# A change to a kernel

A Trainium2 kernel in Tile. Each change is traced through the code before it is run; then its result is given, and at the end why.

## The inputs

From the reference program:

~~~python
D_MODEL = 1024
BATCH = 1
SEQ = 512
DEPTH = 1
D_MIX = D_MODEL
SB_HEADS = 8
SB_HEAD_DIM = 64
SB_WIDTH = SB_HEADS * SB_HEAD_DIM
RW_HEADS = 8
RW_HEAD_DIM = 64
RW_WIDTH = RW_HEADS * RW_HEAD_DIM
LORA_W = 64
LORA_A = 64
LORA_G = 128
RW_IN = 3 * RW_WIDTH + LORA_W + LORA_A + LORA_G
SB_IN = 3 * SB_WIDTH
N_IN = SB_IN + RW_IN
Q_BLOCK = 128
N_GROUPS = 4
EXPERTS_PER_GROUP = 8
N_EXPERTS = N_GROUPS * EXPERTS_PER_GROUP
TOP_K_IN_GROUP = 2
D_EXPERT = 256
RMS_EPS = 1e-6
GN_EPS = 64e-5
HEAD_DIM = 64
A_Q_HEADS = 8
A_KV_HEADS = 2
A_WINDOW = 128
B_GROUPS = ((128, 1), (512, 4), (2048, 16))
B_HEADS_PER_GROUP = 8
A_WIDTH = A_Q_HEADS * HEAD_DIM
B_WIDTH = B_HEADS_PER_GROUP * HEAD_DIM
N_BRANCHES = 2
N_BUCKETS = 32
MAX_DISTANCE = 1024
REL_HEADS = A_Q_HEADS + len(B_GROUPS) * B_HEADS_PER_GROUP
IN_WIDTH = sum(PROJ_SIZES)
EPS = 1e-6
NEG_INF = -1e30
_drawn_inputs = setup_inputs
def setup_inputs(seed=0):
    out = dict(first_inputs(seed))
    for name, value in second_inputs(seed + 1).items():
        if name != "x":
            out[name + "_2"] = value
    return out
def setup_inputs(seed=0):
    import zlib
    import numpy as np
    out = dict(_drawn_inputs(seed))
    spreads = {}
    factors = {'sb_out_g': 3.172,
     'rw_w2': 4.104,
     'rw_a0': 3.041,
     'rw_k_k': 3.72,
     'rw_k_a': 4.116,
     'rw_ln_w': 3.579,
     'rw_ln_b': 4.055,
     'router_grp_b': 6.473,
     'router_exp_b': 5.078,
     'final_norm_g': 2.838,
     'norm_gain_2': 8.0,
     'q_norm_a_2': 8.0,
     'k_norm_a_2': 8.0,
     'q_norm_b_2': 8.0,
     'k_norm_b_2': 8.0,
     'sink_a_2': 8.0,
     'b_merge_2': 8.0}
    for name, (base, spread) in spreads.items():
        noise = np.random.default_rng([zlib.crc32(name.encode()), seed]).standard_normal(out[name].shape)
        drawn = base * np.exp(spread * noise) if base else spread * noise
        out[name] = jnp.asarray(drawn.astype(out[name].dtype))
    for name, factor in factors.items():
        out[name] = (out[name] * factor).astype(out[name].dtype)
    return out
~~~

## The kernel

This version passes the check below. Parts that the changes do not touch are left out, as marked.

~~~python
import math
from contextlib import ExitStack
import numpy as np
import concourse.bass as bass
import concourse.tile as tile
from concourse import mybir
from concourse.masks import make_identity
F = mybir.dt.float32
R = mybir.dt.float32r
BF = mybir.dt.bfloat16
I32 = mybir.dt.int32
AF = mybir.ActivationFunctionType
OP = mybir.AluOpType
# ... lines 14 to 16 left out
S, D = 512, 1024
NT = S // 128
KD = D // 128
# ... lines 20 to 32 left out
CST = {}
# ... lines 34 to 38 left out
BIAS = [(128, 128, 384, 1, 1, 0), (64, 64, 256, 1, 1, 512), (64, 0, 128, 4, 1, 896), (64, 0, 128, 4, 4, 1152)]
# ... lines 40 to 42 left out
    for hw, off, width, stride, dil, c0 in BIAS:
# ... lines 44 to 54 left out
ROWS = {}
# ... lines 56 to 62 left out
def make_consts():
    c = np.zeros((128, CST_W), np.float32)
    def put(n, a):
        c0, w = CST[n]
        c[:a.shape[0], c0:c0 + w] = a
# ... lines 68 to 89 left out
    tok = np.stack([np.broadcast_to(128 * np.arange(4)[None, :] - 512, (128, 4)), np.broadcast_to(q[:, None], (128, 4))], 2)
# ... lines 91 to 99 left out
    for n, (_, k) in ROWS.items():
# ... lines 101 to 149 left out
class K:
# ... lines 151 to 161 left out
    def split(self, src, hi, lo, scale=None):
        nc = self.nc
        if scale is None:
            i = nc.scalar.activation(hi, src, AF.Copy)
            j = nc.vector.tensor_tensor(lo, src, hi.bitcast(F), op=OP.subtract)
        else:
            i = nc.scalar.activation(hi, src, AF.Copy, scale=scale)
            j = nc.vector.scalar_tensor_tensor(lo, src, scale, hi.bitcast(F), op0=OP.mult, op1=OP.subtract)
        return i.ins, j.ins
    def mm3(self, out, lh, ll, rh, rl, first, last):
        mm = self.nc.tensor.matmul
        mm(out, lh, rh, start=first, stop=False)
        mm(out, lh, rl, start=False, stop=False)
        mm(out, ll, rh, start=False, stop=last)
# ... lines 176 to 186 left out
        self.DR = self.pool("dram", space=DRAM)
    def consts(self, pool, first, last):
        c0, c1 = CST[first][0], CST[last][0] + CST[last][1]
# ... lines 190 to 196 left out
    def pc(self, n, j):
        r0, k = ROWS[n]
        return self.par[:, r0 + j:r0 + j + 1]
    def pa(self, name="pa"):
        return self.PS.tile([128, 512], F, name=name, tag="pa", bufs=2)
    def pb(self, name="pb"):
        return self.PS.tile([128, 512], F, name=name, tag="pb", bufs=2)
    def p1(self, name, tag):
        return self.PS.tile([128, 512], F, name=name, tag=tag, bufs=1)
    def bias_vectors(self, el):
# ... lines 207 to 210 left out
        self.vec = self.DR.tile([32, NVEC], F, name="vec")
        for c0 in range(0, NVEC, 512):
            n = min(512, NVEC - c0)
            oh = el("oh")
            nc.gpsimd.dma_start(oh[0:33, 0:n], a["buckets"][:, c0:c0 + n])
# ... lines 216 to 218 left out
            nc.scalar.activation(nv[0:32, 0:n], ps[0:32, 0:n], AF.Copy, scale=-1.0)
            nc.gpsimd.dma_start(self.vec[:, c0:c0 + n], nv[0:32, 0:n])
    def rsqrt(self, out, ss, scale, eps):
        nc = self.nc
        nc.vector.tensor_scalar(out, ss, scale, eps, op0=OP.mult, op1=OP.add)
# ... lines 224 to 229 left out
    def phase1(self):
        nc, a = self.nc, self.a
        tt, ts, stt = nc.vector.tensor_tensor, nc.vector.tensor_scalar, nc.vector.scalar_tensor_tensor
# ... lines 233 to 235 left out
        one = lambda name, shape, dt=F, **kw: self.t(P1, name, shape, dt, **kw)
# ... lines 237 to 241 left out
        def wsplit(src, shape, w=None):
            if w is None:
                w = wload(src, shape)
            wh, wl = (one(n, list(shape), R, tag="wx", bufs=4) for n in ("wh", "wl"))
            self.split(w, wh, wl)
            return wh, wl
        def dense(jobs):
            nxt = jobs[0][0]()
            for j, (_, run) in enumerate(jobs):
                cur = nxt
                nxt = jobs[j + 1][0]() if j + 1 < len(jobs) else None
                yield from run(*cur)
        def fm(j, sink):
            def run(wh, wl):
                ps = self.p1("u", ("pw", "so")[j - 2]) if j in (2, 3) else self.pa("u")
                for k in range(KD):
                    self.mm3(ps, wh[:, k, :], wl[:, k, :], xh(k), xl(k), k == 0, k == KD - 1)
                    if k == 3:
                        yield 2.6
                sink(ps)
                yield 2.6
            return lambda: wsplit(a["wi"][j], (128, KD, 128)), run
        PA = self.PA = self.tc.alloc_tile_pool(name="p1a", bufs=1, side="right", reuse_waits="tile")
        a_ = lambda name, shape, dt=F, **kw: self.t(PA, name, shape, dt, **kw)
# ... lines 266 to 269 left out
        vs = self.t(self.RG, "vs", [128, NT, 512], tag="ew4")
        pcd = a_("pcd", [128, 4, NCH])
        nb = [a_("nb", [4, 512], bufs=2) for _ in range(2)]
        PB = self.tc.alloc_tile_pool(name="p1b", bufs=1, side="right", reuse_waits="tile")
        PE = self.tc.alloc_tile_pool(name="p1e", bufs=1, side="right", reuse_waits="tile")
        e_ = lambda name, shape, dt=F, **kw: self.t(PE, name, shape, dt, **kw)
        el = lambda name, shape=(128, 512), dt=F: e_(name, list(shape), dt, tag="el", bufs=EL)
# ... lines 277 to 282 left out
        w0 = wload(a["wi"][0], (128, KD, 128))
        for k in range(1, KD // 2):
            xload(k)
        ps = self.pb("prow")
        nc.tensor.transpose(ps[:, :NROWS], rows, eye[:NROWS, :NROWS])
        par = nc.vector.tensor_copy(self.par, ps[:, :NROWS])
        r0, n = ROWS["shift_mu"]
        ts(self.omu, self.par[:, r0:r0 + n], -1.0, 1.0, op0=OP.mult, op1=OP.add)
        r0, n = ROWS["rw_k_a"]
        omka = a_("omka", [128, n])
        ts(omka, self.par[:, r0:r0 + n], -1.0, 1.0, op0=OP.mult, op1=OP.add)
        ones = el("ones", [128, 128])
        nc.gpsimd.memset(ones, 1.0)
        sa = [el("sa") for _ in range(2)]
        with self.tc.issue_after(par.ins):
            first = wsplit(None, (128, KD, 128), w0)
            for k in range(KD):
                x = xT[k // 4][:, k % 4, :]
                self.tc.keep_in_program_order(nc.scalar.activation(xh(k), x, AF.Copy, scale=self.pc("norm_mix_g", k)))
                stt(xl(k), x, self.pc("norm_mix_g", k), xh(k).bitcast(F), op0=OP.mult, op1=OP.subtract)
# ... lines 303 to 312 left out
        def norm():
# ... lines 314 to 323 left out
            nc.scalar.activation(rsb, rsp, AF.Copy)
# ... lines 325 to 333 left out
        for p in range(4):
            ts(hrk[:, p, :], hind[:, p % 2, :], self.pc("rw_r_k", p), None, op0=OP.mult)
# ... lines 336 to 338 left out
        def lerp(ps, j, out, view=lambda z: z):
# ... lines 340 to 343 left out
            nc.scalar.activation(y, u[:, 1:513], AF.Copy, scale=self.omu[:, j:j + 1])
            stt(out, view(u[:, 0:512]), self.pc("shift_mu", j), view(y), op0=OP.mult, op1=OP.add)
        late_bonus = []
        def rw_dense(hf):
# ... lines 348 to 358 left out
            def key(j):
                def f(ps):
                    p = 2 * hf + j
                    lerp(ps, 4 + p, kt[j])
                    if j == 1:
                        for q in range(2):
                            sq[q] = el("sq")
                            nc.scalar.activation(sq[q], kt[q], AF.Square, scale=self.pc("rw_k_k", 2 * hf + q))
# ... lines 367 to 388 left out
            def elem(p, j):
# ... lines 390 to 395 left out
                nc.scalar.activation(sg, yw, AF.Sigmoid, bias=self.pc("rw_w0", p))
                al = el("al")
                nc.scalar.activation(al, ya, AF.Sigmoid, bias=self.pc("rw_a0", p))
# ... lines 399 to 403 left out
                def decay(sgn):
                    dd = el("dd", [128, NCH, 65])
                    nc.gpsimd.memset(dd[:, :, 0:1], 0.0)
                    nc.scalar.activation(dd[:, :, 1:65], ch(sg), AF.Exp, scale=sgn * CDEC)
# ... lines 408 to 414 left out
                stt(kk, k, self.pc("rw_k_k", p), rnb, op0=OP.mult, op1=OP.mult)
# ... lines 416 to 418 left out
                gt(kk, al, kk, op=OP.mult)
                tt(bk[p][:, :, 0:64], Pi[:, :, 1:65], ch(kk), op=OP.mult)
                nc.scalar.activation(al, al, AF.Identity, scale=self.pc("rw_k_a", p), bias=omka[:, p:p + 1])
                gt(al, al, k, op=OP.mult)
                gt(bk[p][:, :, 64:128], Pi[:, :, 1:65], ch(al), op=OP.mult)
                gt(k, r, al, op=OP.mult)
# ... lines 425 to 429 left out
            late_bonus.append(bonus)
# ... lines 431 to 436 left out
        def rwkv(hf, states=iter(()), gate=iter(())):
            rw_ = lambda name, shape, dt=F, **kw: self.t(PB, name, shape, dt, **kw)
# ... lines 439 to 441 left out
            tiles = {}
# ... lines 443 to 455 left out
            def inverse():
# ... lines 457 to 463 left out
                for b in range(2):
                    bs = slice(32 * b, 32 * b + 32)
# ... lines 466 to 470 left out
                nc.scalar.activation(X8[64:128, 0:1024], X8[0:64, 0:1024], AF.Copy)
# ... lines 472 to 480 left out
                nc.scalar.activation(fv[:, :, 0, :], TT[0:64], AF.Copy)
# ... lines 482 to 486 left out
                tiles["T"] = T2.rearrange("p (a c h) t -> p a c h t", a=2, h=2)
                yield CR[hf][1]
            def front_a(p):
                W = self.t(self.RG, "W", [128, NCH, 2, 128], tag=f"ew{1 + 2 * (p % 2)}")
                tiles[p] = [bk[p], W]
                for c4 in range(2):
# ... lines 493 to 495 left out
                    nc.scalar.activation(bk[p][:, c4 * 4:c4 * 4 + 4, :], ps.rearrange("p (c t) -> p c t", t=128), AF.Copy)
# ... lines 497 to 501 left out
                    nc.scalar.activation(W[0:64, c4 * 4:c4 * 4 + 4, :, 0:64], pqv[0:64], AF.Copy)
                    nc.scalar.activation(W[64:128, c4 * 4:c4 * 4 + 4, :, 64:128], pqv[64:128], AF.Copy)
# ... lines 504 to 509 left out
                for h in range(2):
                    nc.scalar.activation(W[0:64, :, h, 64:128], ps[64 * h:64 * h + 64, :].rearrange("p (c t) -> p c t", t=64), AF.Copy)
                    yield CR[hf][2]
            def front_b(p):
                pp = p % 2
                BK, W = tiles[p]
                T = tiles["T"][:, pp]
# ... lines 517 to 531 left out
                for c4 in range(2):
# ... lines 533 to 537 left out
                    for h in range(2):
# ... lines 539 to 542 left out
                        else:
                            nc.scalar.activation(wv, pv, AF.Copy, scale=-1.0)
# ... lines 545 to 547 left out
                for c in range(NCH):
                    for h in range(2):
                        hs = slice(64 * h, 64 * h + 64)
# ... lines 551 to 554 left out
                for c in range(NCH):
                    for h in range(2):
                        hs = slice(64 * h, 64 * h + 64)
# ... lines 558 to 564 left out
                tiles[p] += [Rt, Mt, bv]
                yield CR[hf][3]
                if p % 2:
                    self.half = hf + 1
            def chain(p):
                pp = p % 2
                BK, W, Rt, Mt, _ = tiles[p]
# ... lines 572 to 574 left out
                for c in range(NCH):
                    if c < NCH - 1:
                        for h in range(2):
                            hs = slice(64 * h, 64 * h + 64)
# ... lines 579 to 582 left out
                    for h in range(2):
                        hs = slice(64 * h, 64 * h + 64)
# ... lines 585 to 589 left out
            def rest(p, po):
                pp = p % 2
                O = dd_("O", [128, NCH, 64])
                nc.scalar.activation(O, po.rearrange("p (c t) -> p c t", t=64), AF.Copy)
# ... lines 594 to 604 left out
                bv = tiles[p][4]
# ... lines 606 to 608 left out
                for c in range(NCH):
                    for h in range(2):
                        hs = slice(64 * h, 64 * h + 64)
                        nc.tensor.matmul(ps[hs, c * 64:(c + 1) * 64], O[hs, c, :], eye[hs, hs], start=True, stop=True)
                y = rw_("zo", [128, 512], bufs=4)
                ts(y, ps, self.pc("rw_ln_w", p), self.pc("rw_ln_b", p), op0=OP.mult, op1=OP.add)
# ... lines 615 to 622 left out
            def whole(p):
                po = yield from chain(p)
                yield from rest(p, po)
            p0, p1 = pr2
            yield from blend((chunks(p0), 1), (states, SW[0]))
            if hf == 0:
                late_bonus.pop()()
            yield from blend((chunks(p1), 1), (gate, SW[1]))
            yield from blend((inverse(), SW[2]), (front_a(p0), SW[3]))
            yield from blend((front_b(p0), SW[4]), (front_a(p1), SW[3]))
            yield from blend((front_b(p1), SW[4]), (whole(p0), SW[5]))
            tails[hf] = p1, chain(p1), rest
        sb_ = lambda name, shape, dt=F, **kw: self.t(SB, name, shape, dt, **kw)
# ... lines 636 to 639 left out
        def vjob(c, kh, st):
            def run(wh, wl):
                if kh == 0:
                    st[c] = [self.pa("v") for _ in range(2)]
                for i in range(NT):
                    ps = st[c][i // 2][:, (i % 2) * 256:(i % 2) * 256 + 256]
                    for k in range(4):
                        t0 = slice(i * 128, (i + 1) * 128)
                        self.mm3(ps, xh(4 * kh + k)[:, t0], xl(4 * kh + k)[:, t0], wh[:, k, :], wl[:, k, :],
                                 kh == 0 and k == 0 and i % 2 == 0, kh == 1 and k == 3 and i % 2 == 1)
                    if i % 2:
                        for m in (i - 1, i) if kh else ():
                            nc.scalar.activation(vs[:, m, c * 256:(c + 1) * 256], st[c][i // 2][:, (m % 2) * 256:(m % 2) * 256 + 256],
                                                 AF.Copy, scale=rs[:, m:m + 1])
                        yield 2.6
            return lambda: wsplit(a["wv"][c, kh], (128, 4, 256)), run
        oT, turn = [None] * 4, []
        def sb(p):
# ... lines 658 to 660 left out
            def s0(i, h):
                N = 128 * (i + 1)
                hs = slice(64 * h, 64 * h + 64)
# ... lines 664 to 666 left out
                nc.scalar.activation(sm[:, 0:N], pz[:, 0:N], AF.Sigmoid, scale=-0.125)
                sp = s2_("sp")
                nc.scalar.activation(sp[:, 0:N], pz[:, 0:N], AF.Sigmoid, scale=0.125)
# ... lines 670 to 678 left out
            def s1(i, h):
# ... lines 680 to 685 left out
                nc.scalar.activation(wt[:, 0:N], pw[:, 0:N], AF.Copy)
                st[i, h] = wt
            def s2(i, h):
# ... lines 689 to 691 left out
                o = slice((2 * i + h) * 64, (2 * i + h) * 64 + 64)
                c0 = (2 * p + h) * 64
                for b in range(i + 1):
                    nc.tensor.matmul(po[:, o], wt[:, b * 128:(b + 1) * 128], vs[:, b, c0:c0 + 64], start=(b == 0), stop=(b == i))
            def fin0():
                on = s2_("on")
                nc.scalar.activation(on, st["o"], AF.Copy)
# ... lines 699 to 706 left out
            def fin1():
# ... lines 708 to 711 left out
                nc.scalar.activation(oT[p], ps, AF.Copy, scale=self.pc("sb_out_g", p))
                self.dump(f"osb{p}", oT[p])
            n = len(inst)
            for j in range(n + 2):
                if j == 2 and turn:
                    turn.pop()()
                if j < n:
                    s0(*inst[j])
                if 0 <= j - 1 < n:
                    s1(*inst[j - 1])
# ... lines 722 to 725 left out
            turn.append(fin1)
# ... lines 727 to 729 left out
        def parts(r):
            for k in range(K0[r], K0[r] + 2):
                self.split(zo[k - 4] if k > 3 else oT[k], oh(2 * r + k - K0[r]), ol(2 * r + k - K0[r]))
        def wo_first():
            nonlocal oh, ol, acc
            oh, ol = self.halves("oh", "ol")
            while self.half < 2:
# ... lines 737 to 742 left out
            yield from dense([wo_rows(r, c) for r in range(2) for c in range(2)])
        def wo_mm(i, r, w):
            ps = self.pa("wo")
            t0 = slice(i * 128, (i + 1) * 128)
            for k in range(2):
                self.mm3(ps, oh(2 * r + k)[:, t0], ol(2 * r + k)[:, t0], w[0][:, k, :], w[1][:, k, :], k == 0, k == 1)
# ... lines 749 to 751 left out
        def wo_rows(r, c):
            def run(*w):
                for i in range(NT):
                    o = acc[i // 2][:, i % 2, c * 512:(c + 1) * 512]
                    tt(o, o, wo_mm(i, r, w), op=OP.add)
                    yield 1.3
            return wo_load(r, c), run
        def wo_last():
            def run(*w0):
                w = [w0, wo_load(3, 1)()]
                late = []
                for i, c in ((0, 0), (1, 0), (0, 1), (1, 1), (2, 0), (2, 1), (3, 0), (3, 1)):
                    o = slice(c * 512, (c + 1) * 512)
                    tt(self.h[:, i, o], acc[i // 2][:, i % 2, o], wo_mm(i, 3, w[c]), op=OP.add)
                    for g in late:
                        next(g, None)
                    if c:
                        late.append(self.route(i, xn[i], one))
                        next(late[-1])
                    yield 1.3
                for g in late:
                    for _ in g:
                        pass
            return wo_load(3, 0), run
        def run(g):
            for _ in g:
                pass
        def mixing():
            yield from rwkv(0)
            po = []
            def states():
                po.append((yield from tails[0][1]))
            def gate():
                p, _, rest = tails[0]
                yield from rest(p, po[0])
            yield from rwkv(1, states(), gate())
            p, c, rest = tails[1]
            z = yield from c
            yield from rest(p, z)
        def filler():
            nonlocal SB, qk
            vst = {}
            yield from dense([vjob(c, kh, vst) for c in range(2) for kh in range(2)])
            yield from dense(rw_dense(1))
# ... lines 796 to 799 left out
            while self.half < 1:
                yield 0.0
            qk = self.t(self.LG, "qk", [128, 4, 512], tag="ew14"), one("qk", [128, 4, 512], tag="rb", bufs=2)
            for p in range(5):
                gens = []
                if p < 4:
                    gens.append((dense([fm(14 + 2 * p + j, sink_qk(2 * p + j)) for j in range(2)]), SW[6]))
                if p:
                    gens.append((sb(p - 1), SW[7]))
                if p == 4:
                    gens.append((wo_first(), SW[8]))
                yield from blend(*gens)
        SB = qk = None
        self.half = 0
        for n, _ in enumerate(dense(rw_dense(0))):
# ... lines 815 to 819 left out
        run(mix(mixing(), fill))
        run(fill)
        turn.pop()()
# ... lines 823 to 830 left out
        for n, _ in enumerate(dense([wo_rows(2, c) for c in range(2)] + [wo_last()])):
            if n == 4:
                self.router_weights()
            if n > 1 and self.nload < 14:
                self.load()
        self.dump("h1", self.h, lambda d: d.rearrange("(i p) f -> p i f", p=128))
        P1.release()
    def experts(self):
        nc, a = self.nc, self.a
        E = self.E = self.tc.alloc_tile_pool(name="p2a", bufs=1, side="right", reuse_waits="tile")
        e_ = lambda name, shape, dt=F: self.t(E, name, shape, dt)
# ... lines 842 to 846 left out
        self.xr = self.DR.tile([512, 1024], F, name="xr")
# ... lines 848 to 855 left out
        r0, _ = ROWS["norm_ffn_g"]
        self.router_weights = lambda: nc.vector.tensor_tensor(rw, rw, self.par[:, r0:r0 + 8, None].to_broadcast([128, 8, 36]), op=OP.mult)
    def ring(self):
        self.LG = self.tc.alloc_tile_pool(name="ringl", bufs=1, reuse_waits="tile")
        self.RG = self.tc.alloc_tile_pool(name="ringr", bufs=1, side="right", reuse_waits="tile")
# ... lines 861 to 873 left out
    def load(self, n=1):
        for _ in range(n):
            m = self.nload
            if m >= 96:
                return
            q, r = m // 6, m % 6
            nm, e = "gud"[r // 2], 2 * q + r % 2
            src, c = {"g": ("exp_w_gate", 8), "u": ("exp_w_up", 8), "d": ("exp_w_down", 2)}[nm]
            w = self.slot([128, c, 2048 // c], F, f"e{nm}{e}")
            self.nc.sync.dma_start(w, self.a[src][0][e].rearrange("(p c) f -> p c f", c=c))
            self.EW[nm, e] = w
# ... lines 885 to 903 left out
    def phase2(self):
# ... lines 905 to 907 left out
        t = lambda name, shape, dt=F, **kw: self.t(P, name, shape, dt, **kw)
        tt, ts, red = nc.vector.tensor_tensor, nc.vector.tensor_scalar, nc.vector.tensor_reduce
        stt = nc.vector.scalar_tensor_tensor
        self.load(16 - self.nload)
# ... lines 912 to 936 left out
        tt(eg, lg, b3(gm, 4), op=OP.subtract)
# ... lines 938 to 952 left out
        tt(e2, m2, m1, op=OP.subtract)
# ... lines 954 to 966 left out
        tok = self.c("tok").rearrange("p (i v) -> p i v", v=2)
        for j in range(2):
            for v in range(2):
                nc.gpsimd.tensor_tensor(meta[:, j, :, :, v, :], Mk[:, j], tok[:, :, v, None, None].to_broadcast([128, NT, 2, 16]), op=OP.mult)
# ... lines 971 to 1012 left out
        tt(ok, self.rest, w, op=OP.mult)
        tt(tmp, Mv, ok[:, :, :, None].to_broadcast([128, 2, NT, 32]), op=OP.mult)
        tt(cmb, tmp[:, 0], tmp[:, 1], op=OP.add)
        self.cmbd = self.DR.tile([32, 512], F, name="cmbd")
# ... lines 1017 to 1036 left out
        with self.tc.issue_after(self.cmb_out):
            self.load(ER - self.nload)
        P = self.tc.alloc_tile_pool(name="p2f", bufs=1, reuse_waits="tile")
        io = self.c("io512")
        def ffn_up(q):
# ... lines 1042 to 1051 left out
            for n, c0 in (("g", 0), ("u", 256)):
                for c in range(8):
                    for k in range(2):
                        es = slice(64 * k, 64 * k + 64)
                        nc.tensor.matmul(ph[es, c0:c0 + 256], xt[:, c, es], EW[n, 2 * q + k][:, c, :], start=(c == 0), stop=(c == 7))
            hm = t("hm", [128, 2, 128], bufs=HB)
            g, u = (ph[:, c0:c0 + 256].rearrange("p (q c) -> p c q", c=2) for c0 in (0, 256))
# ... lines 1059 to 1062 left out
        def ffn_down(q, hm):
# ... lines 1064 to 1067 left out
            nc.scalar.activation(hT, pT[:, 0:256].rearrange("p (c s) -> p c s", c=2), AF.Copy)
            yh = t("yh", [128, 1024], R, bufs=2)
            yl = t("yl", [128, 1024], R, bufs=2)
            for hf in range(2):
                pd = self.p1("pd", "po" if hf else "pst")
                for c in range(2):
                    for k in range(2):
                        es = slice(64 * k, 64 * k + 64)
                        nc.tensor.matmul(pd[es, :], hT[:, c, es], EW["d", 2 * q + k][:, c, hf * 512:(hf + 1) * 512],
                                         start=(c == 0), stop=(c == 1))
                o = slice(hf * 512, (hf + 1) * 512)
                self.split(pd, yh[:, o], yl[:, o], tb[:, q, 1:2])
# ... lines 1080 to 1082 left out
        def combine(ys, after=None):
# ... lines 1084 to 1096 left out
        def ahead():
            e_ = lambda name, dt=F: self.slot([128, 2, D], dt, name, True)
# ... lines 1099 to 1101 left out
            for kh in range(2):
                self.pin = self.split(w[:, 4 * kh:4 * kh + 4, :], hv[0][:, kh], hv[1][:, kh])
# ... lines 1104 to 1109 left out
            self.x2d = self.DR.tile([512, 1024], F, name="x2d")
            self.st3 = self.t(self.E, "st3", [128, 4, NT])
        def last(i):
            if i == 0:
                e_ = lambda name, dt=F: self.slot([128, 2, D], dt, name, True)
                self.junk = [e_("junk") for _ in range(2)]
# ... lines 1116 to 1118 left out
            s0, s1, r0, r = (self.st3[:, k, i:i + 1] for k in range(4))
            nc.scalar.activation(junk, h, AF.Square, accum_out=s0)
            if i == 0:
                nc.gpsimd.tensor_tensor(junk, h, self.fg, op=OP.mult)
                nc.scalar.activation(junk, junk, AF.Square, accum_out=s1)
            else:
                nc.vector.tensor_tensor_reduce(junk, junk, self.fg2, 1.0, 0.0, op0=OP.mult, op1=OP.add, accum_out=s1)
            ts(r, s0, 1e-6 / D, 1e-12, op0=OP.mult, op1=OP.add)
            stt(r, s1, 1.0 / D, r, op0=OP.mult, op1=OP.add)
# ... lines 1128 to 1130 left out
        for q in range(17):
# ... lines 1132 to 1137 left out
            if q:
                with ExitStack() as x:
# ... lines 1140 to 1142 left out
                    ys.append(ffn_down(q - 1, up))
                self.load(6)
# ... lines 1145 to 1150 left out
    def overflow(self):
        nc, a, tc = self.nc, self.a, self.tc
        tt = nc.vector.tensor_tensor
        n = nc.values_load(self.nrest[0:1, 0:1], min_val=0, max_val=1024)
        with tc.If(n > 0):
            P = tc.alloc_tile_pool(name="po", bufs=1, side="right")
            t = lambda name, shape, dt=F, **kw: self.t(P, name, shape, dt, **kw)
            gf = t("gfo", [128, 8])
            nc.sync.dma_start(gf, a["norm_ffn_g"][0].rearrange("(p c) -> p c", c=8))
            for i0 in (0, 2):
                xT = t("xTo", [128, 8, 256])
                for i in range(2):
                    xn = t("xno", [128, 8, 128], tag="W", bufs=2)
                    nc.sync.dma_start(xn.rearrange("p c q -> p (c q)"), self.xr[(i0 + i) * 128:(i0 + i + 1) * 128, :])
                    for c in range(8):
                        ps = self.pb("xTop")
                        nc.tensor.transpose(ps[:, 0:128], xn[:, c, :], self.ident)
                        nc.scalar.activation(xT[:, c, i * 128:(i + 1) * 128], ps[:, 0:128], AF.Copy, scale=gf[:, c:c + 1])
                with tc.For_i(0, 32, 1) as e:
# ... lines 1170 to 1177 left out
                    ph = [self.pa("guo") for _ in range(2)]
# ... lines 1179 to 1185 left out
                    for i in range(2):
                        hm = t("hmo", [128, 2, 128])
                        g, u = (ph[i][:, c0:c0 + 256].rearrange("p (q c) -> p c q", c=2) for c0 in (0, 256))
# ... lines 1189 to 1194 left out
                        nc.scalar.activation(hT[:, i], pT[:, 0:256].rearrange("p (c s) -> p c s", c=2), AF.Copy)
                    wd = [W("exp_w_down", 1, h) for h in range(2)]
                    for i in range(2):
                        for hf in range(2):
# ... lines 1199 to 1201 left out
                            hv = self.h[:, i0 + i, hf * 512:(hf + 1) * 512]
                            nc.vector.scalar_tensor_tensor(hv, pd, cc[:, i0 + i:i0 + i + 1], hv, op0=OP.mult, op1=OP.add)
            P.release()
    def phase3(self):
        nc, a = self.nc, self.a
        tt, ts, red = nc.vector.tensor_tensor, nc.vector.tensor_scalar, nc.vector.tensor_reduce
        P = self.tc.alloc_tile_pool(name="p3", bufs=1, reuse_waits="tile")
        t = lambda name, shape, dt=F, **kw: self.t(P, name, shape, dt, **kw)
        eye = self.ident
        gpar = t("gpar", [128, 2])
        for j, n in enumerate(("q_norm_a_2", "q_norm_b_2")):
            ts(gpar[:, j:j + 1], self.pc(n, 0), -0.125, None, op0=OP.mult)
# ... lines 1214 to 1219 left out
        def load(src, kd=KD):
            w = t("w3", [128, kd, 256], tag="wr", bufs=2)
            nc.sync.dma_start(w, src)
            return w
        ahead = load(a["w2"][1])
        gg = t("gg", [128, KD])
        r0, r1 = ROWS["final_norm_g"][0], ROWS["norm_gain_2"][0]
        tt(gg, self.par[:, r0:r0 + KD], self.par[:, r1:r1 + KD], op=OP.mult)
        ah = t("ah", [128, KD, S], R)
        al = t("al", [128, KD, S], R)
        def turn(k, i0, n):
            ps = self.pb("x3T")
            for j in range(n):
# ... lines 1233 to 1240 stand in the diff
        yT = self.h.rearrange("p i f -> p (i f)").rearrange("p (a b s) -> p a b s", a=2, b=4)
# ... lines 1242 to 1252 stand in the diff
                else:
                    wh, wl = wx("wh3", [128, 4, 256]), wx("wl3", [128, 4, 256])
                    self.split(w[:, 4 * kh:4 * kh + 4, :], wh, wl)
                if kh == 0:
                    ps = [self.pa("tm") for _ in range(2)]
                for i in range(NT):
# ... lines 1259 to 1274 stand in the diff
                self.split(w[:, :, j * 128:(j + 1) * 128], wh, wl)
                ps = self.pa("fm")
                for k in range(kd):
# ... lines 1278 to 1284 stand in the diff
                sq = t("qsq", [128, 256], bufs=2)
                nc.scalar.activation(sq, ps, AF.Square)
# ... lines 1287 to 1295 stand in the diff
                for j, (raw, ss, h) in enumerate(pair):
                    tt(sc[:, :, 64 * j:64 * j + 64], raw[:, :, 64 * h:64 * h + 64],
                       ss[:, :, h:h + 1].to_broadcast([128, NT, 64]), op=OP.mult)
# ... lines 1299 to 1305 stand in the diff
            pend = None
            for sec, post in steps:
                n, it = 0, iter(())
                g, r = sec, None
                while True:
                    try:
                        next(g)
                    except StopIteration as e:
                        r = e.value
                        break
                    yield
                    n += 1
                    if n == 2 and pend is not None:
                        yield from pend
                        pend = None
                if pend is not None:
                    yield from pend
                pend = post(r) if post else None
            if pend is not None:
                for _ in range(wait):
                    yield
                yield from pend
        def scores(qt, kt, segs, bias, Pt, nm, sm, init):
            pz = [self.pb("az") for _ in range(2)]
            off = 0
            loc = []
            for (i, k0, k1, n) in segs:
                for j in range(2):
                    rows = slice(64 * j, 64 * j + 64)
                    nc.tensor.matmul(pz[j][:, off:off + k1 - k0], qt[rows, i * 128:(i + 1) * 128], kt[rows, k0:k1], start=True, stop=True)
                loc.append((i, k0, k1, n, off))
# ... lines 1337 to 1342 left out
            for (i, k0, k1, n, o) in loc:
                N = k1 - k0
                for j in range(2):
                    nc.scalar.activation(Pt[:, n, j, 0:N], Pt[:, n, j, 0:N], AF.Exp, bias=nm[:, n, j:j + 1], scale=-1.0,
                                         accum_out=sm[:, n, j:j + 1])
        def bias_half(g, heads):
            hw, off, W, stride, dil, c0 = BIAS[g]
# ... lines 1350 to 1352 left out
            for h0, n in heads:
                nc.gpsimd.dma_start(b[:, at:at + n, :], bass.AP(tensor=v.tensor, offset=v.offset + h0 * NVEC + c0,
                                                                ap=[[1, 128], [NVEC, n], [1, W]]))
                at += n
            def f(h):
                def z(i, j, k0, k1):
                    return b[:, h(j), W - (k1 - i * 128 + off):W - (k0 - i * 128 + off)]
                return z
            return f
        qaT, kaT = [], []
        va = t("va", [128, NT, 128])
        raws = []
        def keep(x):
            raws.append(x)
            return None
# ... lines 1368 to 1378 stand in the diff
            for c in range(2):
                for i in range(NT):
                    for p in (2 * c, 2 * c + 1):
                        units.append((c, i, p))
            st = {}
            n = len(units)
            for j in range(n + 2):
                if j < n:
                    c, i, p = units[j]
                    if bt[c] is None:
                        bt[c] = bias_half(0, [(2 * c, 2), (2 * c + 4, 2)])
# ... lines 1390 to 1393 left out
                    scores(qaT[p], kaT[0], [(i, k0, k1, 0)], bt[c](lambda j, p=p: 2 * j + p % 2), Pt, nm, sm, lambda j: nsink[:, p + 4 * j:p + 4 * j + 1])
# ... lines 1395 to 1402 left out
                if 0 <= j - 1 < n:
                    Pt, k0, k1 = st[j - 1]
                    PT = []
                    for h in range(2):
# ... lines 1407 to 1411 left out
                        PT.append(z)
                    st[j - 1] = PT, k0, k1
                if 0 <= j - 2 < n:
# ... lines 1415 to 1419 left out
                    o = slice((p % 2) * 128, (p % 2) * 128 + 128)
                    for m, b in enumerate(range(k0, k1, 128)):
                        for h in range(2):
                            nc.tensor.matmul(po[64 * h:64 * h + 64, o], va[:, b // 128, 64 * h:64 * h + 64], PT[h][:, m * 128:(m + 1) * 128],
                                             start=(b == k0), stop=(b + 128 == k1))
                    if p % 2:
                        nc.vector.tensor_copy(yaT[:, 2 * c:2 * c + 2, i * 128:(i + 1) * 128], po[:, 0:256].rearrange("p (a b) -> p a b", a=2))
                yield
        def qk_b(half):
            qT, kT = [[] for _ in range(3)], [[] for _ in range(3)]
            steps = []
# ... lines 1431 to 1439 stand in the diff
            vs, v0 = q_("vbs", [128, NT, 256]), q_("vb0", [64, 256])
            raw = t("raw", [128, NT, 256], bufs=2)
            def put(dst):
                def f(i, ps):
# ... lines 1444 to 1457 stand in the diff
        W0 = [(0, 192), (64, 320), (192, 448), (320, 512)]
        def att_b(half, qT, kT, vs, v0, vv):
            segs = [[[(i, *W0[i], i) for i in (0, 1)], [(i, *W0[i], i) for i in (2, 3)]]]
            segs += [[[(i, i * 128, i * 128 + 128, i) for i in range(NT)]]] * 2
            bt = [bias_half(g + 1, [(8 * (g + 1) + 4 * half, 4)]) for g in range(3)]
            pairs = []
            for p in range(2):
                Pt = [q_(f"Pb{g}", [128, NT, 2, 128 if g else 256], bufs=2) for g in range(3)]
                nm, sm = q_("nmb", [128, 3, NT, 2], bufs=2), q_("smb", [128, 3, NT, 2], bufs=2)
                for g in range(3):
                    for sg in segs[g]:
# ... lines 1469 to 1474 left out
                sd = self.DR.tile([512, 8], F, name="sd", tag="sd", bufs=2)
# ... lines 1476 to 1492 left out
                fd = self.DR.tile([512, 4], F, name="fd", tag="fd", bufs=2)
# ... lines 1494 to 1498 left out
                pairs.append((Pt, f, fr))
                yield
            work = []
            for p in range(2):
                for g in range(3):
                    for sg in ([segs[g][0], segs[g][1]] if g == 0 else [segs[g][0]]):
                        work.append((p, g, sg))
            st = {}
            n = len(work)
            for u in range(n + 1):
                if u < n:
                    p, g, sg = work[u]
                    Pt, f, fr = pairs[p]
                    blocks = []
                    for (i, k0, k1, m) in sg:
# ... lines 1514 to 1518 left out
                        for c0, c1 in cuts:
                            for j in range(2):
                                blocks.append((i, j, c0, c1, c0 == k0, Pt[g][:, i, j, c0 - k0:c1 - k0]))
                    PT = []
                    for b in range(2):
                        ps = self.p1("pbT", ("pw", "so")[b])
                        z = q_("PT", [128, 512], bufs=4)
                        blk = blocks[4 * b:4 * b + 4]
                        for m, (i, j, c0, c1, _, src) in enumerate(blk):
                            nc.tensor.transpose(ps[0:c1 - c0, m * 128:(m + 1) * 128], src, eye)
                        if all(c1 - c0 == 128 for (_, _, c0, c1, _, _) in blk):
# ... lines 1530 to 1534 left out
                        PT += [(z[0:c1 - c0, m * 128:(m + 1) * 128], i, j, c0, c1, first) for m, (i, j, c0, c1, first, _) in enumerate(blk)]
                    st[u] = PT
                if u >= 1:
# ... lines 1538 to 1541 left out
                    for (z, i, j, c0, c1, first) in st.pop(u - 1):
                        h = slice((2 * p + j) * 64, (2 * p + j) * 64 + 64)
                        rows = slice(64 * j, 64 * j + 64)
                        if g == 0:
                            lhs = v0[0:64, h] if c0 == 0 else vs[0:c1 - c0, c0 // 128, h]
                            nc.tensor.matmul(po[rows, i * 128:(i + 1) * 128], lhs, z, start=(i == 0 and first), stop=False)
                        else:
                            nc.tensor.matmul(po[rows, :].rearrange("p (l r) -> p r l", r=4)[:, i, :], vv[g - 1][:, i, h], z,
                                             start=False, stop=(g == 2 and i == NT - 1))
                    if (u - 1) % 4 == 3:
                        nc.vector.tensor_copy(ybT[:, 2 * half + p, :], po)
                yield
# ... lines 1554 to 1560 stand in the diff
            next(proj)
        self.rsqrt(self.st3[:, 2, :], self.st3[:, 0, :], 1.0 / D, 1e-6)
        for i in range(NT):
            self.tc.keep_in_program_order(nc.vector.scalar_tensor_tensor(
                self.h[:, i, :], self.h[:, i, :], self.st3[:, 2, i:i + 1], self.fg, op0=OP.mult, op1=OP.mult))
            nc.sync.dma_start(self.x2d[i * 128:(i + 1) * 128, :], self.h[:, i, :])
        self.E.release()
        self.RG.release()
        PQ = self.tc.alloc_tile_pool(name="p3q", bufs=1, reuse_waits="tile")
        Q = self.tc.alloc_tile_pool(name="p3a", bufs=1, reuse_waits="tile")
        run((proj, 1))
        yh, yl = [None] * 8, [None] * 8
        rows = lambda z: [z[:, k, :] for k in range(KD)]
        def gated(y, o, c, new):
            def f(j, ps):
# ... lines 1576 to 1582 stand in the diff
            return fm(load(a["w2"][21 + o // 2 + c]), rows(ah), rows(al), KD, f)
        def gates_a():
            for c in range(2):
                yield from gated(yaT, 0, c, slot)
        def take(g, n):
            for _ in range(n):
                yield next(g)
        qT, kT, proj = qk_b(0)
        run((proj, PW[0]), (att_a(), 1))
        for half in range(2):
            vs, v0, vv, proj = v_b(half)
            att = att_b(half, qT, kT, vs, v0, vv)
            run((proj, PW[1 + half]), (take(att, 10), 1))
            if half == 0:
                qT, kT, proj = qk_b(1)
                run((proj, PW[3]), (att, 1))
            else:
                run((gates_a(), PW[4]), (att, 1))
# ... lines 1601 to 1606 left out
        def mg_sink(c):
            def f(j, ps):
                nc.scalar.activation(mg[:, 2 * c + j, :], ps, AF.Sigmoid, bias=self.pc("b_merge_2", 2 * c + j))
            return f
        for c in range(2):
            run((gated(ybT, 4, c, lambda n, dt: self.t(Q, n, [128, 512], dt, bufs=2 if n == "sg" else 4)), 1))
        for c in range(8):
            run((fm(load(a["w2"][25 + c]), rows(ah), rows(al), KD, mg_sink(c)), 1))
        for o, nme in ((0, "wba"), (4, "wbb")):
            def br_sink(c):
                def f(j, ps):
                    z = mg[:, 2 * o + 2 * c + j, :]
                    tt(z, z, ps, op=OP.mult)
                    if o:
                        tt(mg[:, 2 * c + j, :], mg[:, 2 * c + j, :], z, op=OP.add)
                        self.split(mg[:, 2 * c + j, :], ah[:, 2 * c + j, :], al[:, 2 * c + j, :])
                return f
# ... lines 1624 to 1636 stand in the diff
    def all(self):
        self.setup()
        self.phase1()
        self.phase2()
        self.phase3()
_OUT = ((1, 512, 1024), "float32")
def kernel(**inputs):
    import concourse.bacc as bacc
    from concourse.bass_utils import run_bass_kernel_spmd
    nc = bacc.Bacc("TRN2", target_bir_lowering=False, num_devices=1)
    arrays, args = {}, {}
# ... lines 1648 to 1657 left out
~~~

## The check

Each version is built for the chip and then run in the instruction-level simulator with its race detector on. The run must end, and the outputs must be finite and agree with the reference within bounds. A version can fail by a data race, a semaphore race, a deadlock, NaN or inf, wrong values, a read of memory that it has not written, or a refusal by the build. The simulator fills memory that was never written with NaN and refuses most reads of bytes that still belong to an earlier tile. Tile gives a tile its slot at its first write; tiles of one tag take their slots in the order in which the code first writes them, while other ready work may be reordered; a deadlock over slots is found when the kernel is built.

## Change 1, to the kernel above

~~~diff
--- before.py
+++ after.py
@@ -1233,8 +1233,8 @@
                 i = i0 + j
                 nc.tensor.matmul(ps[:, j * 128:(j + 1) * 128], self.h[:, i, k * 128:(k + 1) * 128], self.dg3[:, i, :],
                                  start=True, stop=True)
-            o = slice(i0 * 128, (i0 + n) * 128)
-            self.split(ps[:, 0:n * 128], ah[:, k, o], al[:, k, o], gg[:, k:k + 1])
+            o = lambda z: z[:, k, :].rearrange("p (r l) -> p r l", r=4)[:, :, 32 * i0:32 * (i0 + n)]
+            self.split(ps[:, 0:n * 128].rearrange("p (l r) -> p r l", r=4), o(ah), o(al), gg[:, k:k + 1])
         for k in range(KD):
             turn(k, 0, 2)
         turn_last = lambda: [turn(k, 2, 2) for k in range(KD)]
@@ -1242,11 +1242,7 @@
         yaT, ybT = yT[:, 0], yT[:, 1]
         q_ = lambda name, shape, dt=F, **kw: self.t(Q, name, shape, dt, **kw)
         slot = lambda name, dt=F: self.t(PQ, name, [128, 512], dt, tag="qk", bufs=17)
-        tiles = {
-            1: lambda z, i: z[:, i * 128:(i + 1) * 128],
-            4: lambda z, i: z.rearrange("p (l r) -> p r l", r=4)[:, i, :],
-        }
-        def tok(w, dil, sink):
+        def tok(w, sink):
             for kh in range(2):
                 if w is None:
                     wh, wl = self.hv0[kh]
@@ -1259,16 +1255,16 @@
                     o = lambda i: ps[i // 2][:, (i % 2) * 256:(i % 2) * 256 + 256]
                     for k in range(4):
                         z = 4 * kh + k
-                        self.mm3(o(i), tiles[dil](ah[:, z, :], i), tiles[dil](al[:, z, :], i), wh[:, k, :], wl[:, k, :],
+                        self.mm3(o(i), ah[:, z, i * 128:(i + 1) * 128], al[:, z, i * 128:(i + 1) * 128], wh[:, k, :], wl[:, k, :],
                                  z == 0 and i % 2 == 0, z == KD - 1 and i % 2 == 1)
                     if i % 2:
                         if kh:
                             sink(i - 1, o(i - 1))
                             sink(i, o(i))
                         yield
-        def tm(c0, dil, sink):
+        def tm(c0, sink):
             w = None if c0 == 0 else ahead if c0 == 256 else load(a["w2"][c0 // 256])
-            yield from tok(w, dil, sink)
+            yield from tok(w, sink)
         def fm(w, xh, xl, kd, sink):
             for j in range(2):
                 wh, wl = wx("wh3", [128, kd, 128]), wx("wl3", [128, kd, 128])
@@ -1278,7 +1274,7 @@
                     self.mm3(ps, wh[:, k, :], wl[:, k, :], xh[k], xl[k], k == 0, k == kd - 1)
                 sink(j, ps)
                 yield
-        def normed(c0, dil):
+        def normed(c0):
             raw = t("raw", [128, NT, 256], bufs=2)
             ss = t("qss", [128, NT, 4], bufs=2)
             def sink(i, ps):
@@ -1287,9 +1283,9 @@
                 nc.scalar.activation(raw[:, i, :], ps, AF.Copy)
                 red(ss[:, i, :], sq.rearrange("p (h t) -> p h t", t=64), axis=AX.X, op=OP.add)
                 self.rsqrt(ss[:, i, :], ss[:, i, :], 1.0 / 64, 1e-6)
-            yield from tm(c0, dil, sink)
+            yield from tm(c0, sink)
             return raw, ss
-        def turned(blocks, gain, out):
+        def turned(blocks, gain, out, dil):
             for n, pair in enumerate(blocks):
                 z = slot("qkT")
                 sc = q_("qsc", [128, NT, 128], bufs=2)
@@ -1299,7 +1295,10 @@
                 ps = self.p1("qT", ("pw", "so")[n % 2])
                 for i in range(NT):
                     nc.tensor.transpose(ps[:, i * 128:(i + 1) * 128], sc[:, i, :], eye)
-                nc.scalar.activation(z, ps, AF.Copy, scale=gain)
+                if dil == 1:
+                    nc.scalar.activation(z.rearrange("p (l r) -> p r l", r=4), ps.rearrange("p (r l) -> p r l", r=4), AF.Copy, scale=gain)
+                else:
+                    nc.scalar.activation(z, ps, AF.Copy, scale=gain)
                 out.append(z)
                 yield
         def late(*steps, wait=0):
@@ -1368,11 +1367,13 @@
         def after_q(x):
             raws.append(x)
             (r0, s0), (r1, s1) = raws[0], raws[1]
-            return turned([((r0, s0, p), (r1, s1, p)) for p in range(4)], gpar[:, 0:1], qaT)
+            return turned([((r0, s0, p), (r1, s1, p)) for p in range(4)], gpar[:, 0:1], qaT, 1)
         def after_k(x):
             r, s = x
-            nc.scalar.activation(va, r[:, :, 128:256], AF.Copy)
-            return turned([((r, s, 0), (r, s, 1))], self.pc("k_norm_a_2", 0), kaT)
+            vd = self.DR.tile([512, 128], F, name="vad")
+            nc.gpsimd.dma_start(vd.rearrange("(p r) x -> p r x", r=4), r[:, :, 128:256])
+            nc.gpsimd.dma_start(va, vd.rearrange("(i p) x -> p i x", p=128))
+            return turned([((r, s, 0), (r, s, 1))], self.pc("k_norm_a_2", 0), kaT, 1)
         def att_a():
             units = []
             bt = [None] * 2
@@ -1431,9 +1432,9 @@
             for g in range(3):
                 dil = 4 if g else 1
                 for c0, gain, lst in ((768, gpar[:, 1:2], qT), (2304, self.pc("k_norm_b_2", 0), kT)):
-                    def post(x, gain=gain, out=lst[g]):
-                        return turned([((x[0], x[1], 2 * p), (x[0], x[1], 2 * p + 1)) for p in range(2)], gain, out)
-                    steps.append((normed(c0 + 512 * g + 256 * half, dil), post))
+                    def post(x, gain=gain, out=lst[g], dil=dil):
+                        return turned([((x[0], x[1], 2 * p), (x[0], x[1], 2 * p + 1)) for p in range(2)], gain, out, dil)
+                    steps.append((normed(c0 + 512 * g + 256 * half), post))
             return qT, kT, late(*steps, wait=QW[half])
         def v_b(half):
             vv = []
@@ -1444,14 +1445,16 @@
                     nc.scalar.activation(dst[:, i, :], ps, AF.Copy)
                 return f
             def gen():
-                yield from tm(3840 + 256 * half, 1, put(raw))
-                nc.gpsimd.dma_start(vs[0:64, :, :], raw[64:128, :, :])
-                nc.gpsimd.dma_start(vs[64:128, 0:3, :], raw[0:64, 1:4, :])
-                nc.gpsimd.dma_start(v0, raw[0:64, 0, :])
+                yield from tm(3840 + 256 * half, put(raw))
+                vd = self.DR.tile([512, 256], F, name="vbd", tag="vbd", bufs=2)
+                nc.gpsimd.dma_start(vd.rearrange("(p r) x -> p r x", r=4), raw)
+                nc.gpsimd.dma_start(vs[:, 0:3, :], vd[64:448].rearrange("(i p) x -> p i x", p=128))
+                nc.gpsimd.dma_start(vs[0:64, 3, :], vd[448:512])
+                nc.gpsimd.dma_start(v0, vd[0:64])
                 for g in (1, 2):
                     v = q_(f"vb{g}", [128, NT, 256])
                     vv.append(v)
-                    yield from tm(3840 + 512 * g + 256 * half, 4, put(v))
+                    yield from tm(3840 + 512 * g + 256 * half, put(v))
             return vs, v0, vv, gen()
         nat = lambda z: z.rearrange("(i p) x -> p i x", p=128)
         res = lambda z: z.rearrange("(p r) x -> p r x", r=4)
@@ -1554,7 +1557,7 @@
         def run(*gens):
             for _ in blend(*gens):
                 pass
-        proj = late((normed(0, 1), keep), (normed(256, 1), after_q), (normed(512, 1), after_k))
+        proj = late((normed(0), keep), (normed(256), after_q), (normed(512), after_k))
         next(proj)
         turn_last()
         for _ in range(3):
@@ -1576,7 +1579,8 @@
                 z = new("sg", F)
                 nc.scalar.activation(z, ps, AF.Sigmoid)
                 tt(z, z, ps, op=OP.mult)
-                tt(z, z, y[:, 2 * c + j, :], op=OP.mult)
+                tt(z.rearrange("p (r l) -> p r l", r=4), z.rearrange("p (r l) -> p r l", r=4),
+                   y[:, 2 * c + j, :].rearrange("p (l r) -> p r l", r=4), op=OP.mult)
                 k = o + 2 * c + j
                 yh[k], yl[k] = new("yh3", R), new("yl3", R)
                 self.split(z, yh[k], yl[k])
@@ -1624,13 +1628,14 @@
             for c in range(4):
                 run((fm(load(a[nme][c], 4), yh[o:o + 4], yl[o:o + 4], 4, br_sink(c)), 1))
         x2 = self.h
-        nc.sync.dma_start(x2, self.x2d.rearrange("(i p) f -> p i f", p=128))
+        nc.sync.dma_start(x2, self.x2d.rearrange("(p r) f -> p r f", r=4))
+        out = a["out"][0].rearrange("(p r) f -> p r f", r=4)
         for c in range(4):
             def out_sink(i, ps):
                 o = self.t(Q, "oo", [128, 256], bufs=3)
                 tt(o, ps, x2[:, i, c * 256:(c + 1) * 256], op=OP.add)
-                nc.sync.dma_start(a["out"][0, i * 128:(i + 1) * 128, c * 256:(c + 1) * 256], o)
-            run((tok(load(a["wo2"][c]), 1, out_sink), 1))
+                nc.sync.dma_start(out[:, i, c * 256:(c + 1) * 256], o)
+            run((tok(load(a["wo2"][c]), out_sink), 1))
         Q.release()
         PQ.release()
         P.release()
~~~

### Trace

Step 1, inventory in diff order.
- `turn`: the split of the PSUM tile "x3T" now writes `ah`, `al` through a permuted view, column r*128 + l for token 4l + r.
- `tok`, `tm`: the `tiles` table and `dil` go; the stationary operand is `ah[:, z, i*128:(i+1)*128]`.
- `normed` loses `dil`; `turned` gains it and for dil 1 writes `z` through `(l r)`.
- `after_k`: `va` goes through a new DRAM tile "vad".
- `qk_b`: `dil` is passed to `turned`. `v_b`: `vs`, `v0` go through a DRAM tile "vbd", bufs=2.
- the `proj = late(...)` call.
- `gated`: the product with `y` is permuted.
- end: `x2` load and `out` store use `(p r)`; `tok` loses its argument.

Step 2, index map of `turn`. For i0=0, n=2 the source is `ps[:, 0:256]`, token 4l'+r, viewed as [128, 4, 64]. The target is `[:, :, 32*i0:32*(i0+n)]` = l 0..63 of each of the four r blocks. For i0=2 the source column 4l'+r is token 256+4l'+r = 4(64+l')+r, and the target is l 64..127. Shapes agree at [128, 4, 64] and the map is a consistent permutation. Dim 0 remains the partition; ScalarE and VectorE read PSUM with fp32 elements and write SBUF, which is legal. The VectorE instruction has one PSUM tensor input, and its other tensor input `hi` is in SBUF.

Step 3, coverage after each call. `turn(k, 0, 2)` for all k writes columns 0..63, 128..191, 256..319, 384..447 of `ah[:, k, :]` and `al[:, k, :]`. `turn_last` writes columns 64..127, 192..255, 320..383, 448..511. Before the change the first call covered 0..255 and the last 256..511. Question: does any reader sit between the two calls and depend on the old split?

Step 4, the readers between the calls. The order of the code is `proj = late((normed(0), keep), ...)`, then `next(proj)`, then `turn_last()`, then `for _ in range(3):`. The first `next(proj)` enters `late`, takes `g = sec` = `normed(0)` and runs `next(g)`. `normed` makes the handles `raw`, `ss` and goes into `tm(0, sink)`; `c0 == 0` gives `w = None`; `tok` starts with kh=0 and `wh, wl = self.hv0[kh]`.
- i=0: `for k in range(4)`, z=0..3, `self.mm3(o(i), ah[:, z, 0:128], al[:, z, 0:128], ...)`. No yield, as i % 2 is 0.
- i=1: z=0..3, `ah[:, z, 128:256]`, and then `if i % 2:` reaches `yield`.
So 2 x 4 x 3 = 24 matmuls are issued before `turn_last()` has been called. They read columns 0..255 of `ah` and `al` for z=0..3.

Step 5, comparing sets. Columns read: 0..255. Columns written by then: 0..63 and 128..191 in that range. Columns 64..127 and 192..255 have no earlier writer. Could another line fill them? `ah = t("ah", [128, KD, S], R)` is a fresh tile in pool "p3"; its only earlier writes are the `turn(k, 0, 2)` loop. The printed lines between the loop and `next(proj)` are definitions, with the left-out ones lying inside those definitions. `br_sink` writes `ah` much later. Could Tile hold the matmul until `turn_last`? Dependencies come from access history in the order traced: the read precedes the write, so the edge made is write-after-read, with `turn_last` waiting for the matmul. No schedule can supply the data. In the old code the same call read 0..255, all of which had been written, so the position was sound only for the natural column order.

Step 6, what the read meets. The bytes hold NaN fill if nothing ever used them, or bytes of an earlier tile from a released pool at that address. Both are a read of memory not written by this tile. The first affected instruction is the i=0, z=0 matmul with `ah[:, 0, 0:128]` as stationary operand: 64 of its 128 columns are unwritten.

Step 7, `turned`. In `sc[:, i, :]` partition p is token 4p+i. The transposes give `ps` columns r*128+l. For dil 1 the write through `(l r)` places token 4l+r at column 4l+r, natural order, as `scores` wants. For dil 4 the plain copy gives residue blocks, equal to the old `tiles[4]`. Shapes match at [128, 4, 128].

Step 8, the DRAM bounces. `vd.rearrange("(p r) x -> p r x")` receives `r[p, r]` = token 4p+r, so `vd` is in token order. `va` read as `(i p)` puts token 128i+p at [p, i], matching `va[:, b // 128, ...]`. In `v_b`, `vd[64:448]` is 384 rows = 3 x 128, so `vs[p, b]` is token 64+128b+p; `vd[448:512]` fills `vs[0:64, 3]` and `vd[0:64]` fills `v0`. The old copies gave the same tokens. The Trainium skill's page on DMA says two DMAs on one queue are not ordered and that the reader needs the first one's completion semaphore; here `vd` is a Tile tile, so Tile puts in that wait. "vbd" is given bufs=2, and it is traced once for each of the two halves.

Step 9, `gated` and the end. `z` is in (r l) order from the permuted `ah`; `y` in token order is read as `(l r)` into [r, l], so elements pair up. `yh`, `mg` and the rewritten `ah` all remain permuted. `tok(load(a["wo2"][c]), out_sink)` then yields partition p, tile i = token 4p+i, and both `x2` and `out` use `(p r)`. These indices close. `x2` is still read from `x2d`, stored in token order.

Step 10, weighing. All permutations agree, and no race or space fault is seen in the printed lines. The fault is the matmul group of the first `next(proj)`, traced before `turn_last()`, whose reads include half-blocks written only afterwards. It is certain on every schedule and comes at the start of phase 3's projections, before any value could be compared. The forecast is a failure by a read of unwritten memory; NaN would only be its consequence.

Verdict before the run: it reads memory that it has not written, or goes out of bounds (chance of passing: 4 in 100).

### Result

The version read memory that it had not written, or went out of bounds.

~~~text
RuntimeError: Attempt to read data for sbuf tensor ah_6273 (id: 723) accessed memory that's potentially conflicting with
  - eu28_5794 (line 873, 
~~~

## Trying a fix

Steps 4 to 6 found it: `ah_6273` (id 723) is the tile `ah`; its unwritten columns still belong to `eu28_5794`, an expert weight; the message is cut after line 873. The repair must trace both halves before any `tok` read, so `turn_last()` goes ahead of the first `next(proj)`.

~~~diff
--- before.py
+++ after.py
@@ -1559,6 +1559,6 @@
                 pass
         proj = late((normed(0), keep), (normed(256), after_q), (normed(512), after_k))
+        turn_last()
         next(proj)
-        turn_last()
         for _ in range(3):
             next(proj)
~~~

With both `turn` passes traced first, all 512 columns of `ah` and `al` have writers before the 24 matmuls, and Tile makes those reads wait. No tile or byte is added; `turn` takes "pb" and `tok` takes "pa", so no slot cycle appears, and `self.h` is scaled only later. The remaining risk is a second fault in the DRAM bounces or permuted views, which the first run never reached; their indices close, so a pass is likely. Chance of passing: 88 in 100.

The patched version passed the check.

The run confirms that tracing `turn_last()` before the first `next(proj)` cures the fault; the patched version was not run on a chip. Each tile of 128 columns holds the 128 tokens of one residue modulo 4, drawn from all 512 tokens, so with this permutation a read of it needs both turns of its `k`. The 24 matmuls read only k = 0 to 3, so tracing the second turns of k = 4 to 7 ahead of them as well is more than they need. It gives up the early place of 24 matmuls ahead of the second turns. No part of the change is taken back, and the printed code shows no other place to mend.

## Why change 1 failed

Dependencies follow the order traced, so a write traced after a read cannot feed it; the stated check refuses most reads of bytes that still belong to an earlier tile, and it refused this one. Before the change the first turns wrote columns 0..255, all that the early call read. A chip would be harmed: those matmuls would take stale bytes as stationary operand and give wrong projections for half the tokens in those tiles.

The trace in hindsight. Steps 4 and 5 decided it, by setting the columns read before `turn_last()` against those written by then. Step 6 left open NaN fill or an earlier tile's bytes; the message settles the latter. It does not name the instruction, so the matmul at i=0, z=0 is likely. Step 5 leaned in part on left-out lines for there being no other writer; the message agrees with it. The patched version keeps the permutations, DRAM bounces and `(p r)` output of steps 7 to 9, so their indices hold in the simulator.

To carry over. When a change permutes the columns that a producer writes in parts, list the columns each part now covers and compare them with what every consumer traced between the parts reads.
